# A change to a kernel

A Trainium2 kernel in raw Bass. Each change is traced through the code before it is run; then its result is given, and at the end why.

## The inputs

From the reference program:

~~~python
D_MODEL = 2048
BATCH = 1
SEQ = 512
DEPTH = 2
DEC_BATCH = 1
DEC_SEQ = 32
PAST_LEN = 256
CHUNK = 64
QBLOCK = 128
HEAD_DIM = 128
GROUP_W = D_MODEL // 4
H_FOX = GROUP_W // HEAD_DIM
H_BAND = GROUP_W // HEAD_DIM
H_SWA_Q = GROUP_W // HEAD_DIM
H_SWA_KV = H_SWA_Q // 2
H_MEM = 4
MEM_HD = GROUP_W // H_MEM
N_MEM = 256
BAND_PREV = 8
BAND_CTX = BAND_PREV * CHUNK
SWA_WINDOW = 128
SWA_PREV = SWA_WINDOW // CHUNK
REL_CLIP = 128
ROPE_THETA = 10000.0
LN_EPS = 1e-5
FORGET_BIAS_INIT = 3.0
NEG_INF = -1e30
ALPHA = (2 * DEPTH) ** 0.25
BETA = (8 * DEPTH) ** -0.25
FOX_W = H_FOX * HEAD_DIM
BAND_W = H_BAND * HEAD_DIM
SWA_Q_W = H_SWA_Q * HEAD_DIM
SWA_KV_W = H_SWA_KV * HEAD_DIM
MEM_W = H_MEM * MEM_HD
IN_SIZES = (FOX_W, FOX_W, FOX_W, H_FOX, BAND_W, BAND_W, BAND_W, SWA_Q_W, SWA_KV_W, SWA_KV_W, MEM_W, D_MODEL)
IN_TOTAL = sum(IN_SIZES)
kernel_name = 'hybrid_streaming_encoder_step'
~~~

The reference program's inputs, by name, type and shape:

~~~text
x_prompt: float32 [1, 512, 2048]
x_sample: float32 [1, 32, 2048]
cache_fox_k: float32 [2, 1, 256, 4, 128]
cache_fox_v: float32 [2, 1, 256, 4, 128]
cache_fox_logf: float32 [2, 1, 256, 4]
cache_band_k: float32 [2, 1, 256, 4, 128]
cache_band_v: float32 [2, 1, 256, 4, 128]
cache_swa_k: float32 [2, 1, 128, 2, 128]
cache_swa_v: float32 [2, 1, 128, 2, 128]
cache_mem_k: float32 [2, 1, 256, 4, 128]
cache_mem_v: float32 [2, 1, 256, 4, 128]
mem_prompt: float32 [1, 256, 2048]
ln_in_g: float32 [2048]
ln_in_b: float32 [2048]
w_in: float32 [2, 2048, 6660]
b_f: float32 [2, 4]
rel_bias: float32 [2, 4, 257]
sinks: float32 [2, 4]
w_mem_kv: float32 [2, 2048, 1024]
w_out: float32 [2, 2048, 2048]
ln_g: float32 [2, 2048]
ln_b: float32 [2, 2048]
~~~

## The kernel

This version passes the check below. Parts that the changes do not touch are left out, as marked.

~~~python
from contextlib import ExitStack
from itertools import count
import concourse.bass as bass
from concourse import mybir
ALU = mybir.AluOpType
ACT = mybir.ActivationFunctionType
F32 = mybir.dt.float32
F32R = mybir.dt.float32r
AX_X = mybir.AxisListType.X
P = 128
DM = 2048
KC = DM // P
SEQ, DEC, PAST = 512, 32, 256
TOK = SEQ + DEC
HALF = TOK // 2
DEPTH = 2
NMEM = 256
HD = 128
GH = 4
HEADS = 4 * GH
ALPHA = (2 * DEPTH) ** 0.25
EPS = 1e-5
SCALE = HD ** -0.5
NEG = -1e30
RELW = SEQ + P
TILES = [(i * P, P) for i in range(SEQ // P)] + [(SEQ, DEC)]
NT = len(TILES)
MEM_TILES = 2 * GH
HEAD_TILES = 4
PAIR_TILES = 10
PAIRS = 2
# ... lines 32 to 35 left out
LT = O0 + KC
V_UNITS = 2 * GH + PAIRS
K_LOADS = 2 * GH + PAIRS + GH
Q_SPLITS = 3 * GH
class Group:
    def __init__(self, blocks, cached, own, place, sink=False):
        self.blocks, self.cached, self.own, self.place, self.sink = blocks, cached, own, place, sink
        self.width = [P * len(b) for b in blocks] + [P * cached + own]
        self.at = [sum(w + 1 for w in self.width[:i]) for i in range(NT)]
        self.order = [i for _, _, i in place]
CAUSAL = [list(range(i + 1)) for i in range(4)]
FOX = Group(CAUSAL, 2, DEC, [(1, 0, 2), (1, 384, 0), (2, 0, 1), (0, 0, 3), (3, 0, 4)])
BAND = Group(CAUSAL, 2, DEC, [(1, 0, 2), (1, 384, 0), (2, 0, 1), (0, 0, 3), (3, 0, 4)])
SWA = Group([[0], [0, 1], [1, 2], [2, 3]], 1, DEC, [(0, 0, 1), (0, 256, 2), (1, 0, 3), (1, 256, 0), (2, 0, 4)], sink=True)
MEM = Group([[0, 1]] * 4, 2, 0, [(0, 0, 0), (0, 256, 1), (1, 0, 2), (1, 256, 3), (2, 0, 4)])
SW = sum(w + 1 for w in FOX.width)
PTW = 10 * P + 3 * DEC
LN_PLAN = [("mem", 0), ("mem", 1), ("stat", 0), ("mem", 2), ("mem", 3), ("mem", 4), ("mem", 5), ("mv", 4),
           ("mem", 6), ("mv", 5), ("mem", 7), ("mv", 6), ("forget", 0), ("mv", 7)]
NORMED_DVE = {3: 3, 4: 3, 5: 3, 6: 3, 7: 4}
NORMED_ACT = {4: 3, 5: 3, 6: 3, 7: 3}
SHARE = [c for c in range(KC) if c % 4 == 3]
LAST_SHARE = [c for c in range(KC) if c % 3 == 2]
LOW_SHARE = [(0, 1, 2, 3, 4, 5, 8, 11, 14), (0, 3, 6, 9, 12, 15)]
NQ = 4
def own(eng, *values):
    out = []
    for v in values:
        if isinstance(v, int):
            out.append(v)
            continue
        reg = eng.alloc_register(f"held{next(REGISTER_NUMBER)}")
        eng.reg_mov(reg, v)
        out.append(eng.snap(reg, min_val=0, max_val=v.max_val))
    return out
REGISTER_NUMBER = count()
class Chain:
    def __init__(self, eng, sem):
        self.eng, self.sem, self.base, self.k = eng, sem, 0, 0
    def start(self, base):
        self.base, self.k = own(self.eng, base)[0], 0
    def step(self, ins):
        ins.then_inc(self.sem, 1)
        self.k += 1
    def wait(self):
        self.eng.wait_ge(self.sem, self.base + self.k)
    def link(self, ins):
        self.step(ins)
        self.wait()
def encoder_step(nc, wt, wff, bff, x_t, mem_t, fox_k, fox_v, fox_logf, band_k, band_v, swa_k, swa_v, mem_k, mem_v,
                 rel_pad, sinks, ln_gt, ln_bt, ident_d, causal_d, swa_mask_d, cos_d, sin_d,
                 y_o, fk_o, fv_o, fl_o, bk_o, bv_o, sk_o, sv_o, mk_o, mv_o):
    with ExitStack() as ctx:
        top = [nc.sbuf_base]
        top[0] += -top[0] % 64
        def sb_at(name, shape, off, dt=F32):
            return nc.alloc_sbuf_tensor_at(name, shape, dt, offset=off)
        def sb(name, shape, dt=F32):
            size = 4
            for s in shape[1:]:
                size *= s
            off = top[0]
            top[0] += size + -size % 64
            return sb_at(name, shape, off, dt)
        def sem(name):
            return ctx.enter_context(nc.semaphore(name))
        GB = ctx.enter_context(nc.psum_tensor("GB", [P, 4, 512], F32))
        AB = ctx.enter_context(nc.psum_tensor("AB", [P, 4, 512], F32))
        XH = sb("XH", [P, KC, TOK], F32R)
        XL = sb("XL", [P, KC, TOK], F32R)
        OY = sb("OY", [P, KC, TOK])
        WR = sb("WR", [P, 2, KC, P])
        WH = sb("WH", [P, 2, KC, P], F32R)
        WL = sb("WL", [P, 2, KC, P], F32R)
        lnb_at = top[0]
        LNB = sb("LNB", [P, 5, TOK])
        ones = sb("ones", [P, P])
        arena = top[0]
        MTH = sb("MTH", [P, KC, NMEM], F32R)
        MTR = sb_at("MTR", [P, KC, NMEM], top[0])
        MTL = sb("MTL", [P, KC, NMEM], F32R)
        arena_end, top[0] = top[0], arena
        KT = sb("KT", [P, TOK])
        QT = sb("QT", [P, TOK])
        VT = sb("VT", [P, TOK])
        ES = sb("ES", [P, TOK])
        GA = sb("GA", [P, TOK])
        V = sb("V", [P, NT, HD])
        S = sb("S", [P, SW])
        PT = sb("PT", [P, PTW])
        KTC = sb("KTC", [P, PAST])
        VC = sb("VC", [P, 2, HD])
        BI = sb("BI", [P, SEQ + PAST + DEC])
        BD = sb("BD", [P, TOK])
        assert top[0] <= arena_end, (top[0], arena_end)
        top[0] = arena_end
        MT = sb_at("MT", [P, 2, NMEM], top[0])
        MVN = sb_at("MVN", [P, 2, NMEM], top[0] + 8 * NMEM)
        XR = sb("XR", [P, 2, TOK])
# ... lines 135 to 143 left out
        WFR = sb("WFR", [P, DEPTH * KC, GH])
        WFF = sb("WFF", [P, KC, 2 * GH], F32R)
        CL = sb("CL", [GH, DEPTH * PAST])
# ... lines 147 to 151 left out
        SPL = sb_at("SPL", [P, 5, TOK], lnb_at, F32R)
        KH, KL, QH, QL, KCH, KCL = (SPL[:, 0, :], SPL[:, 1, :], SPL[:, 2, :], SPL[:, 3, :], SPL[:, 4, 0:PAST],
                                    SPL[:, 4, PAST:2 * PAST])
        SUM1, SUM2, SHIFT, SQ = LNB[:, 0, :], LNB[:, 1, :], LNB[:, 2, :], [LNB[:, 3, :], LNB[:, 4, :]]
        RSTD, NMR, VE, SCR = LNB[:, 0, :], LNB[:, 1, :], LNB[:, 3, :], LNB[:, 4, :]
        NR = LNB[0:GH, 0:2, :].rearrange("p s c -> p (s c)")[:, 0:SEQ + PAST + DEC]
        LF, T1 = LNB[0:GH, 3, :], LNB[0:GH, 4, :]
        x_res = nc.dram_tensor("x_res", (KC, P, TOK), F32, kind="Internal").ap()
        nc_rows = nc.dram_tensor("nc_rows", (GH, SEQ + PAST + DEC), F32, kind="Internal").ap()
        rel_rows = nc.dram_tensor("rel_rows", (DEPTH * GH, P, RELW), F32, kind="Internal").ap()
# ... lines 162 to 166 left out
        raw = [sem("raw0"), sem("raw1")]
        ld_mem = [sem(f"ld_mem{p}") for p in range(NQ)]
# ... lines 169 to 177 left out
        o_mv = [sem("o_mv0"), sem("o_mv1")]
        o_x = sem("o_x")
        o_fl = sem("o_fl")
        o_rows = sem("o_rows")
        o_y = sem("o_y")
        hi = sem("hi")
        lo = sem("lo")
        zd = sem("zd")
        zf = [sem("zf0"), sem("zf1")]
        m_hi = sem("m_hi")
        m_lo = sem("m_lo")
        mu0 = sem("mu0")
        sh = sem("sh")
        zero = sem("zero")
        cen = sem("cen")
        sqr = sem("sqr")
        sm1 = sem("sm1")
        sm2 = sem("sm2")
        st = sem("st")
        m2 = sem("m2")
# ... lines 198 to 243 left out
        N_CONST = 11
        def z2(slot):
            return GB[:, 2 * slot:2 * slot + 2, 0:HALF]
        def split2(t):
            return t.rearrange("p (h c) -> p h c", h=2)
        def normed(r, c):
            share = LAST_SHARE if isinstance(r, int) else SHARE
            by_pool = c in share
            before = sum((k in share) == by_pool for k in range(c))
            each = len(SHARE) if by_pool else KC - len(SHARE)
            return n2[by_pool], r * each + before + 1
        def low_made(l, h, c):
            by_pool = c in LOW_SHARE[h]
            before = sum((k in LOW_SHARE[h]) == by_pool for k in range(c))
            each = len(LOW_SHARE[h]) if by_pool else KC - len(LOW_SHARE[h])
            return ol[h][by_pool], l * each + before + 1
        def make_low(eng, l, h, c):
            cols = slice(h * HALF, (h + 1) * HALF)
            by_pool = c in LOW_SHARE[h]
            eng.wait_ge(oh[h], l * KC + c + 1)
            eng.tensor_tensor(XL[:, c, cols], OY[:, c, cols], XH[:, c, cols].bitcast(F32), ALU.subtract) \
                .then_inc(ol[h][by_pool], 1)
        def pt_col(j):
            return PT[:, P * j:P * (j + 1)]
        def wait_apart(eng, sem, count):
            held, = own(eng, count)
            eng.wait_ge(s_one, 1)
            eng.wait_ge(sem, held)
        @block.sync
        def _(sp):
            sp.dma_start(WR[:, 0, :, :], wt[0]).then_inc(raw[0], 16)
            sp.dma_start(OY[:, 0, :], x_t[:, 0, :]).then_inc(s_x0, 16)
            def load_x(p):
                cs = slice(max(p * KC // NQ, 1), (p + 1) * KC // NQ)
                sp.dma_start(OY[:, cs, :], x_t[:, cs, :]).then_inc(s_x[p], 16)
            load_x(0)
            load_x(1)
            for p in range(NQ):
                cs = slice(p * KC // NQ, (p + 1) * KC // NQ)
                sp.dma_start(MTR[:, cs, :], mem_t[:, cs, :]).then_inc(ld_mem[p], 16)
            sp.dma_start(WR[:, 1, :, :], wt[1]).then_inc(raw[1], 16)
            load_x(2)
            load_x(3)
            for dst, src in ((ident, ident_d), (causal, causal_d), (swam, swa_mask_d), (cos, cos_d), (sin, sin_d),
                             (gT, ln_gt), (bT, ln_bt)):
                sp.dma_start(dst[:, :], src).then_inc(s_const, 16)
            sp.dma_start(snk[:, :], sinks.partition_broadcast(P)).then_inc(s_const, 16)
            sp.dma_start(bF[:, :], bff).then_inc(s_const, 16)
            sp.dma_start(WFR[:, :, :], wff).then_inc(s_const, 16)
            sp.dma_start(CL[:, :], fox_logf).then_inc(s_const, 16)
            with sp.Fori(1, DEPTH * LT // 2) as m:
                nc.cur_bb.disable_value_cache()
                for s in range(2):
                    sp.wait_ge(lo, m * 2 + s - 1)
                    sp.dma_start(WR[:, s, :, :], wt[m * 2 + s]).then_inc(raw[s], 16)
            sp.wait_ge(lo, DEPTH * LT)
            for s in range(2):
                sp.sem_inc(raw[s], 16)
            for c in range(0, KC, 2):
                sp.wait_ge(nx, DEPTH * KC + c + 2)
                sp.dma_start(y_o[c:c + 2].rearrange("c p t -> p c t"), OY[:, c:c + 2, :]).then_inc(o_y, 16)
            sp.wait_ge(o_y, 16 * (KC // 2))
        @block.tensor
        def _(pe):
            def gemm_half(n, s, hf, free, split):
                if hf == 0:
                    pe.wait_ge(lo, n + 1)
                    pe.wait_ge(zf[s], free)
                for k in range(KC):
                    if split is not None:
                        pe.wait_ge(*low_made(split, hf, k))
                    for i, (w, x) in enumerate(((WH, XH), (WL, XH), (WH, XL))):
# ... lines 316 to 318 left out
                if hf == 1:
                    mm.then_inc(zd, 1)
            def gemm(n, m, j, hf=None, split=None):
                for h in (range(2) if hf is None else [hf]):
                    gemm_half(n + j, j % 2, h, m + j // 2, split)
            def scores(g, u, fl=None):
                if g is FOX:
                    pe.wait_ge(flr, fl)
                for j, (b, col, i) in enumerate(g.place):
# ... lines 328 to 342 left out
                    if j == len(g.place) - 1 or g.place[j + 1][0] != b:
                        mm.then_inc(sc[b], 1)
            def turn_probs(g, u):
                pe.wait_ge(pr, 5 * u + 5)
                j = 0
                blocks = [(i, b) for i in range(4) for b in range(len(g.blocks[i]))]
                for j, (i, b) in enumerate(blocks):
                    at = g.at[i] + P * b
                    mm = pe.transpose(AB[:, j // 4, P * (j % 4):P * (j % 4 + 1)], S[:, at:at + P], ident[:, :])
                    if j in (3, 7) or (j == len(blocks) - 1 and j < 7):
                        mm.then_inc(pt, 1)
                for b in range(g.cached):
                    mm = pe.transpose(AB[:, 2, 256 + DEC * b:256 + DEC * (b + 1)],
# ... lines 356 to 360 left out
            def turn_v(m):
                pe.wait_ge(zf[0], m)
                mm = pe.transpose(AB[0:DEC, 2, 352:352 + P], VT[:, SEQ:TOK], ident[:, :])
                mm.then_inc(pt, 1)
                for i in range(4):
                    mm = pe.transpose(AB[:, 3, P * i:P * (i + 1)], VT[:, P * i:P * (i + 1)], ident[:, :])
                mm.then_inc(vt, 1)
            def mix(g, u, kl, vu=None, dm=None):
                pe.wait_ge(pte, 3 * u + 3)
# ... lines 370 to 376 left out
                for i in range(4):
                    for b, kb in enumerate(g.blocks[i]):
                        mm = pe.matmul(AB[:, 3, P * i:P * (i + 1)], V[:, kb, :], pt_col(j),
                                       start=(b == 0), stop=(b == len(g.blocks[i]) - 1))
                        j += 1
                mm.then_inc(pv, 1)
                for b in range(g.cached):
                    mm = pe.matmul(AB[:, 2, 0:DEC], VC[:, b, :], PT[:, 10 * P + DEC * b:10 * P + DEC * (b + 1)],
                                   start=(b == 0), stop=(b == g.cached - 1 and not g.own))
                if g.own:
                    mm = pe.matmul(AB[:, 2, 0:DEC], V[0:DEC, 4, :], PT[0:DEC, 10 * P + 2 * DEC:10 * P + 3 * DEC],
                                   start=False, stop=True)
                mm.then_inc(pv, 1)
            def head(g, n, m, u, kl, vu, fl):
                n, m, u, kl, vu, fl = own(pe, n, m, u, kl, vu, fl)
# ... lines 392 to 441 left out
            def mean_of_first():
                for h in range(2):
                    mm = pe.matmul(AB[:, h, 0:HALF], ones[:, :], OY[:, 0, h * HALF:(h + 1) * HALF],
                                   start=True, stop=True)
                mm.then_inc(mu0, 1)
            def statistics(r):
                pe.wait_ge(sm1, KC * (r + 1) + 1)
                pe.wait_ge(sm2, KC * (r + 1) + 2)
                for i, total in enumerate((SUM1, SUM2)):
                    for h in range(2):
                        mm = pe.matmul(AB[:, 2 * i + h, 0:HALF], ones[:, :], total[:, h * HALF:(h + 1) * HALF],
                                       start=True, stop=True)
                mm.then_inc(st, 1)
            def mem_tile(l, j):
                s, n = j % 2, l * LT + j
                pe.wait_ge(lo, n + 1)
                pe.wait_ge(zf[s], l * (LT // 2) + j // 2 + 1)
                for k in range(KC):
                    if j == 0 and k % (KC // NQ) == 0:
                        pe.wait_ge(m_lo, NQ * l + k // (KC // NQ) + 1)
                    for i, (w, x) in enumerate(((WH, MTH), (WL, MTH), (WH, MTL))):
                        mm = pe.matmul(GB[:, 2 * s, 0:NMEM], w[:, s, k, :], x[:, k, :],
                                       start=(k == 0 and i == 0), stop=(k == KC - 1 and i == 2))
                mm.then_inc(zd, 1)
            pe.wait_ge(s_one, 1)
            pe.wait_ge(s_x0, 16)
            mean_of_first()
            with pe.Fori(0, DEPTH) as layer:
                nc.cur_bb.disable_value_cache()
                l, = own(pe, layer)
                for kind, i in LN_PLAN:
                    if kind == "mem":
                        mem_tile(l, i)
                    elif kind == "stat":
                        statistics(l)
                    elif kind == "forget":
                        pe.wait_ge(ffl, l + 1)
                        for k in range(KC):
                            pe.wait_ge(xl, KC * l + k + 1)
                            for h in range(2):
                                for i, (w, x) in enumerate(((0, XH), (GH, XH), (0, XL))):
                                    mm = pe.matmul(AB[0:GH, h, 0:HALF], WFF[:, k, w:w + GH],
                                                   x[:, k, h * HALF:(h + 1) * HALF],
                                                   start=(k == 0 and i == 0), stop=(k == KC - 1 and i == 2))
                        mm.then_inc(ffd, 1)
                    else:
                        f = i - GH
                        pe.wait_ge(tf, l * GH + max(f, 1))
                        pe.wait_ge(zf[i % 2], l * (LT // 2) + i // 2 + 2)
                        if f == 0:
                            pe.wait_ge(s_const, 16 * N_CONST)
                        for c in range(2):
                            mm = pe.transpose(GB[:, 1 + 2 * (f % 2), P * c:P * (c + 1)],
                                              MT[:, i % 2, P * c:P * (c + 1)], ident[:, :])
                        mm.then_inc(to, 1)
                pe.wait_ge(tf, (l + 1) * GH + 1)
                l, = own(pe, layer)
# ... lines 499 to 520 left out
        def _(act):
            chain = Chain(act, c_al)
            def w_hi(n, s, m):
                act.wait_ge(raw[s], 16 * m)
                act.copy(WH[:, s, :, :], WR[:, s, :, :]).then_inc(hi, 1)
            def tile_done(n, m, j, ahead=True):
                act.wait_ge(zd, n + j + 2)
                if ahead:
                    w_hi(n + j + 2, j % 2, m + j // 2 + 1)
            def exps(g, u, kl=None):
                for j, i in enumerate(g.order):
                    act.wait_ge(mk, 5 * u + j + 1)
                    r, w = TILES[i][1], g.width[i] + g.sink
                    s = S[0:r, g.at[i]:g.at[i] + w]
                    act.activation(s, s, ACT.Exp, bias=nmx[0:r, i:i + 1],
                                   accum_out=esum[0:r, i:i + 1]).then_inc(ex, 1)
            def take_v(vu):
                act.wait_ge(vt, vu + 1)
                act.copy(V[:, 0:4, :], AB[:, 3, :].rearrange("p (b d) -> p b d", b=4)).then_inc(ve, 1)
            def take_o(u, c):
                act.wait_ge(pv, 2 * u + 3)
                act.copy(OY[:, c, 0:SEQ], AB[:, 3, :]).then_inc(oe, 1)
                act.wait_ge(pv, 2 * u + 4)
                act.copy(OY[:, c, SEQ:TOK], AB[:, 2, 0:DEC]).then_inc(oe, 1)
            def gate_exp(s, u):
                act.wait_ge(gd, u + 1)
                act.activation(split2(ES[:, :]), z2(s), ACT.Exp, scale=-1.0).then_inc(eg, 1)
            def take_v_tile(vu):
                act.wait_ge(o_v, 16 * (vu + 1))
                act.copy(split2(VT[:, :]), z2(0)).then_inc(zf[0], 1)
            def k_hi(kl, w, cached):
                act.copy(KH[:, 0:w], KT[:, 0:w])
                act.wait_ge(ld_kc, 16 * (kl + 1))
                act.copy(KCH[:, 0:P * cached], KTC[:, 0:P * cached]).then_inc(kh, 1)
            def head(g, n, m, u, vu, kl, c, rows):
                n, m, u, vu, kl = own(act, n, m, u, vu, kl)
# ... lines 557 to 562 left out
                act.copy(split2(KH), z2(0))
                act.copy(split2(KT[:, :]), z2(0)).then_inc(zf[0], 1)
                act.wait_ge(ld_kc, 16 * (kl + 1))
                act.copy(KCH, KTC[:, :]).then_inc(kh, 1)
                tile_done(n, m, 1)
                act.mul(split2(QH), z2(1), SCALE).then_inc(qh, 1)
# ... lines 569 to 575 left out
            def pair(n, m, u, vu, kl, dm, j):
# ... lines 577 to 603 left out
                exps(MEM, u + 3)
                tile_done(n, m, 7)
                gate_exp(1, u + 1)
                tile_done(n, m, 8)
                gate_exp(0, u + 2)
                take_o(u + 3, 3 * GH + 1 + j * 2)
                tile_done(n, m, 9, ahead=False)
                gate_exp(1, u + 3)
            def mem_load():
                for p in range(NQ):
                    cs = slice(p * KC // NQ, (p + 1) * KC // NQ)
                    act.dma_start(MTR[:, cs, :], mem_t[:, cs, :]).then_inc(ld_mem[p], 16)
            def mem_hi(r):
                for p in range(NQ):
                    cs = slice(p * KC // NQ, (p + 1) * KC // NQ)
                    act.wait_ge(ld_mem[p], 16 * (r + 1))
                    act.copy(MTH[:, cs, :], MTR[:, cs, :]).then_inc(m_hi, 1)
            def take_shift(r):
                act.wait_ge(mu0, r + 1)
                act.mul(split2(SHIFT), AB[:, 0:2, 0:HALF], KC).then_inc(sh, 1)
            def square(r, c, s):
                act.wait_ge(cen, r * KC + c + 1)
                act.wait_ge(sm2, r * KC + c + 1)
                act.activation(SQ[s], OY[:, c, :], ACT.Square).then_inc(sqr, 1)
            def seed(r):
                act.wait_ge(st, r + 1)
                act.activation(split2(SCR), AB[:, 0:2, 0:HALF], ACT.Square).then_inc(m2, 1)
                act.wait_ge(vr, r + 1)
                chain.link(act.activation(SCR, VE, ACT.Ln))
                act.activation(RSTD, SCR, ACT.Exp, scale=-0.5).then_inc(sd, 1)
            def affine(r, c):
                act.wait_ge(*normed(r, c))
                at = r * KC + c
                act.activation(OY[:, c, :], OY[:, c, :], ACT.Identity, bias=bT[:, bass.ds(at, 1)],
                               scale=gT[:, bass.ds(at, 1)]).then_inc(nx, 1)
            def x_hi(l, c):
                affine(l, c)
                act.wait_ge(nx, l * KC + c + 1)
                act.copy(XH[:, c, :], OY[:, c, :]).then_inc(xh, 1)
                if (c + 1) % (KC // NQ) == 0:
                    cs = slice(c + 1 - KC // NQ, c + 1)
                    act.dma_start(x_res[cs].rearrange("c p t -> p c t"), OY[:, cs, :]).then_inc(o_x, 16)
            def mem_done(l, j):
                n, s = l * LT + j, j % 2
                act.wait_ge(zd, n + 2)
                if j < MEM_TILES - 1:
                    w_hi(n + 2, s, l * (LT // 2) + j // 2 + 2)
                if j >= 2:
                    if j - 2 < GH:
                        act.wait_ge(o_mk[s], 16 * (l * (GH // 2) + (j - 2) // 2 + 1))
                    else:
                        act.wait_ge(to, l * GH + j - 2 - GH + 1)
                act.copy(MT[:, s, :], GB[:, 2 * s, 0:NMEM]).then_inc(zf[s], 1)
                if j < GH:
                    act.wait_ge(zf[s], l * (LT // 2) + j // 2 + 2)
                    act.dma_start(mk_o[l, j], MT[:, s, :]).then_inc(o_mk[s], 16)
            w_hi(0, 0, 1)
            take_shift(0)
            for p in range(NQ):
                if p == 1:
                    mem_hi(0)
                if p == 2:
                    w_hi(1, 1, 1)
                with act.Fori(p * KC // NQ // 2, (p + 1) * KC // NQ // 2) as q:
                    nc.cur_bb.disable_value_cache()
                    for s in range(2):
                        square(0, q * 2 + s, s)
            act.wait_ge(s_const, 16 * N_CONST)
            with act.Fori(0, DEPTH) as layer:
                nc.cur_bb.disable_value_cache()
                l, = own(act, layer)
                chain.start(l * 2)
                act.copy(WFF[:, :, 0:GH], WFR[:, bass.ds(l * KC, KC), :]).then_inc(ffh, 1)
                c = 0
                for kind, i in LN_PLAN:
                    if kind == "stat":
                        seed(l)
                    elif kind == "mem":
                        for _ in range(NORMED_ACT.get(i, 0)):
                            x_hi(l, c)
                            c += 1
                        mem_done(l, i)
# ... lines 686 to 691 left out
                l, = own(act, layer)
                act.wait_ge(o_x, 16 * NQ * (l + 1))
                for gi, (g, first) in enumerate(((FOX, A0), (BAND, B0))):
                    with act.Fori(0, GH) as h:
# ... lines 696 to 706 left out
                for h in range(2):
# ... lines 708 to 710 left out
                    for c in range(KC):
                        if h == 0 and c == KC - 1:
                            act.wait_ge(gd, HEADS * (l + 1) + 1)
                        act.copy(XH[:, c, cols], OY[:, c, cols]).then_inc(oh[h], 1)
                act.wait_ge(o_k, 16 * (V_UNITS * (l + 1) + 1))
                act.wait_ge(o_v, 16 * (V_UNITS * (l + 1) + 1))
                mem_load()
                r, = own(act, layer + 1)
                tile_done(n, m, 0)
                take_shift(r)
                tile_done(n, m, 1)
                act.wait_ge(o_fl, 16 * r)
                square(r, 0, 0)
                square(r, 1, 1)
                mem_hi(r)
                with act.Fori(1, KC // 2 - 1) as q:
                    nc.cur_bb.disable_value_cache()
                    for s in range(2):
                        tile_done(n + q * 2, m + q, s)
                        square(r, q * 2 + s, s)
                tile_done(n + KC - 2, m + KC // 2 - 1, 0)
                square(r, KC - 2, 0)
                square(r, KC - 1, 1)
                w_hi(n + KC + 1, 1, m + KC // 2)
            chain.start(DEPTH * 2)
            seed(DEPTH)
            for c in range(KC):
                affine(DEPTH, c)
            for s in range(2):
                act.wait_ge(o_mk[s], 16 * (GH // 2) * DEPTH)
        @block.vector
        def _(dve):
            chain = Chain(dve, c_dl)
            def w_lo(n, s):
                dve.wait_ge(hi, n + 1)
                dve.tensor_tensor(WL[:, s, :, :], WR[:, s, :, :], WH[:, s, :, :].bitcast(F32),
                                  ALU.subtract).then_inc(lo, 1)
            def soft_in(g, u, l=None, j=None, k=0):
                if g is FOX:
                    dve.wait_ge(bdr, 2 * (l * GH + j + 1))
                if g is BAND:
                    dve.wait_ge(bmr, l * GH + j + 1)
                for b, col, i in g.place:
                    t0, r = TILES[i]
                    w, at = g.width[i], g.at[i]
                    dve.wait_ge(sc[b], (l * 2 * GH + (GH if g is BAND else 0) + j if b == 3 else u) + 1)
                    src, dst = AB[0:r, b, col:col + w], S[0:r, at:at + w]
                    def add(c0, c1, bias, ):
                        chain.step(dve.tensor_tensor(dst[:, c0:c1], src[:, c0:c1], bias, ALU.add))
# ... lines 760 to 785 left out
            def soft_out(g, u):
                dve.wait_ge(ex, 5 * u + 5)
                chain.link(dve.reciprocal(rsum[:, 0:NT], esum[:, 0:NT]))
                for i in g.order:
                    r, w = TILES[i][1], g.width[i]
                    s = S[0:r, g.at[i]:g.at[i] + w]
                    dve.tensor_scalar(s, s, rsum[0:r, i:i + 1], None, ALU.mult).then_inc(pr, 1)
# ... lines 793 to 807 left out
            def gate(s, u, c, zf_n):
                dve.wait_ge(eg, u + 1)
                chain.link(dve.tensor_scalar(ES[:, :], ES[:, :], 1.0, None, ALU.add))
                chain.link(dve.reciprocal(ES[:, :], ES[:, :]))
                dve.tensor_tensor(split2(GA[:, :]), z2(s), split2(ES[:, :]), ALU.mult).then_inc(zf[s], 1)
                dve.wait_ge(zf[s], zf_n)
                dve.wait_ge(oe, 2 * u + 4)
                dve.tensor_tensor(OY[:, c, :], OY[:, c, :], GA[:, :], ALU.mult).then_inc(gd, 1)
            def rope(s, dst, sw, k_before=None):
# ... lines 817 to 827 left out
                else:
                    chain.link(add)
                    chain.link(dve.tensor_copy(QH, dst[:, :]))
                    dve.tensor_tensor(QL, dst[:, :], QH.bitcast(F32), ALU.subtract).then_inc(zf[s], 1)
            def k_lo(kl, w, cached):
                dve.wait_ge(kh, kl + 1)
                dve.tensor_tensor(KL[:, 0:w], KT[:, 0:w], KH[:, 0:w].bitcast(F32), ALU.subtract)
                dve.tensor_tensor(KCL[:, 0:P * cached], KTC[:, 0:P * cached], KCH[:, 0:P * cached].bitcast(F32),
                                  ALU.subtract).then_inc(k_low, 1)
            def q_lo(s, qn):
                dve.wait_ge(qh, qn + 1)
                dve.scalar_tensor_tensor(split2(QL), z2(s), SCALE, split2(QH.bitcast(F32)), ALU.mult, ALU.subtract) \
                    .then_inc(zf[s], 1)
            def head(g, n, m, u, vu, kl, l, h, c):
                n, m, u, vu, kl, l = own(dve, n, m, u, vu, kl, l)
                w_lo(n + 1, 1)
                w_lo(n + 2, 0)
                k_lo(kl, TOK, g.cached)
                q_lo(1, l * Q_SPLITS + (GH if g is BAND else 0) + h)
                w_lo(n + 3, 1)
                soft_in(g, u, l, h)
                soft_out(g, u)
                w_lo(n + 4, 0)
                take_probs(g, u, vu)
                gate(1, u, c, m + 2)
            def pair(n, m, u, vu, kl, l, j):
                n, m, u, vu, kl, l = own(dve, n, m, u, vu, kl, l)
                qn = l * Q_SPLITS + 2 * GH + j * 2
                w_lo(n + 1, 1)
                dve.wait_ge(zd, n + 2)
                dve.wait_ge(gd, u + 1)
                rope(0, KT, GA, vu)
                w_lo(n + 2, 0)
                k_lo(kl, TOK, SWA.cached)
                dve.wait_ge(zd, n + 3)
                rope(1, QT, ES)
                w_lo(n + 3, 1)
# ... lines 865 to 867 left out
                take_probs(SWA, u, vu)
                dve.wait_ge(zd, n + 5)
                rope(1, QT, ES)
                w_lo(n + 5, 1)
# ... lines 872 to 880 left out
                soft_out(MEM, u + 2)
                k_lo(kl + 2, NMEM, MEM.cached)
                take_probs(MEM, u + 2)
                w_lo(n + 8, 0)
                gate(0, u, 2 * GH + j * 2, m + 4)
                soft_in(MEM, u + 3)
                soft_out(MEM, u + 3)
                w_lo(n + 9, 1)
                gate(1, u + 1, 2 * GH + 1 + j * 2, m + 4)
                take_probs(MEM, u + 3)
                w_lo(n + 10, 0)
                gate(0, u + 2, 3 * GH + j * 2, m + 5)
                gate(1, u + 3, 3 * GH + 1 + j * 2, m + 5)
            def mem_lo(r):
                for p in range(NQ):
                    cs = slice(p * KC // NQ, (p + 1) * KC // NQ)
                    dve.wait_ge(m_hi, NQ * r + p + 1)
                    dve.tensor_tensor(MTL[:, cs, :], MTR[:, cs, :], MTH[:, cs, :].bitcast(F32), ALU.subtract) \
                        .then_inc(m_lo, 1)
            def shift(r, c):
                centre(c)
                add_up(r, c)
            def centre(c):
                dve.tensor_tensor(OY[:, c, :], OY[:, c, :], SHIFT, ALU.subtract).then_inc(cen, 1)
            def add_up(r, c):
                dve.wait_ge(cen, r * KC + c + 1)
                dve.wait_ge(sm1, r * KC + c + 1)
                dve.tensor_tensor(SUM1, SUM1, OY[:, c, :], ALU.add).then_inc(sm1, 1)
            def rstd(r):
                mean, mean_sq = AB[:, 0:2, 0:HALF], AB[:, 2:4, 0:HALF]
                dve.wait_ge(m2, r + 1)
                dve.scalar_tensor_tensor(split2(VE), mean_sq, EPS, split2(SCR), ALU.add, ALU.subtract).then_inc(vr, 1)
                dve.wait_ge(sd, r + 1)
                chain.link(dve.scalar_tensor_tensor(SCR, RSTD, -0.5, VE, ALU.mult, ALU.mult))
                chain.link(dve.tensor_tensor(SCR, SCR, RSTD, ALU.mult))
                chain.link(dve.scalar_tensor_tensor(RSTD, SCR, 1.5, RSTD, ALU.add, ALU.mult))
                dve.scalar_tensor_tensor(split2(NMR), mean, -1.0, split2(RSTD), ALU.mult, ALU.mult).then_inc(bs, 1)
            def normalise(r, c):
                dve.tensor_tensor(OY[:, c, :], OY[:, c, :], RSTD, ALU.mult).then_inc(n1, 1)
                if c not in SHARE or r is None:
                    dve.wait_ge(n1, DEPTH * KC + n1_last.index(c) + 1 if r is None else r * KC + c + 1)
                    if c == 0:
                        dve.wait_ge(bs, (DEPTH if r is None else r) + 1)
                    dve.tensor_tensor(OY[:, c, :], OY[:, c, :], NMR, ALU.add).then_inc(n2[0], 1)
            n1_last = [c for c in range(KC) if c not in LAST_SHARE]
            def take_turned(l, f):
                dve.wait_ge(to, l * GH + f + 1)
                dve.wait_ge(o_mv[f % 2], 16 * (l * (GH // 2) + f // 2 + 1))
                dve.tensor_copy(MVN[:, f % 2, :], GB[:, 1 + 2 * (f % 2), 0:NMEM]).then_inc(tf, 1)
            dve.memset(esum[:, :], 1.0)
            for released, count in ((zd, 1), (zf[0], 1), (zf[1], 1), (tf, 1), (gd, 1), (oe, 2), (pv, 2), (sm1, 1),
                                    (sm2, 2)):
                dve.sem_inc(released, count)
            dve.memset(one[:, :], 1.0)
            dve.memset(ones[:, :], 1.0 / DM).then_inc(s_one, 1)
            dve.wait_ge(s_one, 1)
            w_lo(0, 0)
            dve.wait_ge(zero, 1)
            dve.wait_ge(sh, 1)
            for step, p in (("centre", 0), ("centre", 1), ("mem", 0), ("weights", 1), ("centre", 2), ("centre", 3)):
                if step == "mem":
                    mem_lo(0)
                    continue
                if step == "weights":
                    w_lo(1, 1)
                    continue
                dve.wait_ge(s_x[p], 16)
                with dve.Fori(p * KC // NQ // 2, (p + 1) * KC // NQ // 2) as q:
                    nc.cur_bb.disable_value_cache()
                    for s in range(2):
                        centre(q * 2 + s)
            dve.wait_ge(cen, KC)
            dve.tensor_reduce(SUM1, OY[:, :, :].rearrange("p c t -> p t c"), AX_X, ALU.add).then_inc(sm1, KC)
            dve.wait_ge(s_const, 16 * N_CONST)
            with dve.Fori(0, DEPTH) as layer:
                nc.cur_bb.disable_value_cache()
                l, = own(dve, layer)
                chain.sem = c_dl
                chain.start(l * CH["ln"])
                dve.wait_ge(ffh, l + 1)
                dve.tensor_tensor(WFF[:, :, GH:2 * GH], WFR[:, bass.ds(l * KC, KC), :], WFF[:, :, 0:GH].bitcast(F32),
                                  ALU.subtract).then_inc(ffl, 1)
                c = 0
                for kind, i in LN_PLAN:
                    if kind == "stat":
                        rstd(l)
                    elif kind == "mem":
                        for _ in range(NORMED_DVE.get(i, 0)):
                            normalise(l, c)
                            c += 1
                        if i < MEM_TILES - 1:
                            w_lo(l * LT + i + 2, i % 2)
                    elif kind == "mv":
                        take_turned(l, i - GH)
                assert chain.k == CH["ln"], ("ln", chain.k)
                chain.sem = c_df
                chain.start(l * CH["ff"])
                dve.wait_ge(ffd, l + 1)
                bf = bF[:, bass.ds(l, 1)]
                chain.link(dve.tensor_scalar(split2(LF), AB[0:GH, 0:2, 0:HALF], bf, None, ALU.add))
                dve.scalar_tensor_tensor(T1, LF, -1.0, LF, ALU.mult, ALU.max).then_inc(ffa, 1)
                dve.wait_ge(ffe, l + 1)
                dve.scalar_tensor_tensor(LF, LF, 0.0, T1, ALU.min, ALU.subtract).then_inc(flr, 1)
                dve.wait_ge(flr, l + 1)
                unit = one[0:GH, 0:1]
# ... lines 986 to 990 left out
                dve.tensor_tensor_scan(NR[:, SEQ + PAST:], unit.broadcast_to([GH, DEC]), LF[:, SEQ:TOK],
                                       NR[:, SEQ + PAST - 1:SEQ + PAST], ALU.mult, ALU.subtract).then_inc(ncr, 1)
                assert chain.k == CH["ff"], ("ff", chain.k)
                l, = own(dve, layer)
# ... lines 995 to 1016 left out
                def residual(c, s, count, xr):
                    dve.wait_ge(zd, count + 1)
                    dve.wait_ge(ld_xr[s], xr)
                    dve.scalar_tensor_tensor(split2(OY[:, c, :]), split2(XR[:, s, :]), ALPHA, z2(s),
                                             ALU.mult, ALU.add).then_inc(zf[s], 1)
                def summed(c, s, q):
                    residual(c, s, n + c + 1, 16 * (l * (KC // 2) + q + 1))
                    dve.wait_ge(zf[s], m + q + 1)
                    shift(r, c)
                n, m = l * LT + O0, l * (LT // 2) + O0 // 2 + 1
                r, = own(dve, layer + 1)
                w_lo(n + 2, 0)
                residual(0, 0, n + 1, 16 * (l * (KC // 2) + 1))
                w_lo(n + 3, 1)
                dve.wait_ge(zero, l + 2)
                dve.wait_ge(sh, l + 2)
                dve.wait_ge(zf[0], m + 1)
                shift(r, 0)
                summed(1, 1, 0)
                mem_lo(l + 1)
                with dve.Fori(1, KC // 2 - 1) as q:
                    nc.cur_bb.disable_value_cache()
                    for s in range(2):
                        w_lo(n + q * 2 + s + 2, s)
                        summed(q * 2 + s, s, q)
                summed(KC - 2, 0, KC // 2 - 1)
                w_lo(n + KC, 0)
                summed(KC - 1, 1, KC // 2 - 1)
                w_lo(n + KC + 1, 1)
            chain.sem = c_dl
            chain.start(DEPTH * CH["ln"])
            rstd(DEPTH)
            for c in n1_last:
                normalise(None, c)
        @block.gpsimd
        def _(pool):
            def sum_up(r, c, s):
                pool.wait_ge(sqr, r * KC + c + 1)
                pool.wait_ge(sm2, r * KC + c + 2)
                pool.tensor_tensor(SUM2, SUM2, SQ[s], ALU.add).then_inc(sm2, 1)
            def less_mean(r, c):
                if r is not None:
                    pool.wait_ge(n1, r * KC + c + 1)
                pool.tensor_tensor(OY[:, c, :], OY[:, c, :], NMR, ALU.add).then_inc(n2[1], 1)
            def x_lo(l, c):
                pool.wait_ge(xh, l * KC + c + 1)
                pool.tensor_tensor(XL[:, c, :], OY[:, c, :], XH[:, c, :].bitcast(F32), ALU.subtract).then_inc(xl, 1)
            pool.memset(LNB[:, 0:2, :], 0.0).then_inc(zero, 1)
            pool.wait_ge(zero, 1)
# ... lines 1066 to 1075 left out
            with pool.Fori(0, DEPTH) as layer:
# ... lines 1077 to 1096 left out
                for s in range(2):
                    pool.wait_ge(o_mk[s], 16 * (GH // 2) * (l + 1))
                    pool.wait_ge(o_mv[s], 16 * ((GH // 2) * (l + 1) + 1))
                wait_apart(pool, o_x, 16 * NQ * (l + 1))
                for s in range(2):
                    pool.dma_start(XR[:, s, :], x_res[s]).then_inc(ld_xr[s], 16)
# ... lines 1103 to 1133 left out
                with pool.Fori(0, PAIRS) as j:
# ... lines 1135 to 1144 left out
                    for k in range(2):
                        pool.wait_ge(sc[2], u + k + 2)
                        wait_apart(pool, o_k, 16 * (vu + 2))
                        pool.dma_start(KT[:, 0:NMEM], mk_o[l, j * 2 + k]).then_inc(ld_km, 16)
                        pool.dma_start(KTC[:, :], mem_k[l, j * 2 + k]).then_inc(ld_kc, 16)
                        wait_apart(pool, pv, 2 * (u + k + 3))
# ... lines 1151 to 1157 left out
                def load_residual(q, s):
                    wait_apart(pool, zf[s], l * (LT // 2) + O0 // 2 + q + 1)
                    pool.dma_start(XR[:, s, :], x_res[q * 2 + s]).then_inc(ld_xr[s], 16)
                with pool.Fori(0, KC // 2 - 1) as q:
# ... lines 1162 to 1173 left out
CH = {"ln": 3, "ff": 3, "fox": 12, "band": 8, "pair": 58}
_OUTS = [(KC, P, TOK), ((DEPTH, GH, P, TOK)), ((DEPTH, GH, P, TOK)), ((DEPTH, GH, TOK)),
         ((DEPTH, GH, P, TOK)), ((DEPTH, GH, P, TOK)), ((DEPTH, PAIRS, P, P + DEC)), ((DEPTH, PAIRS, P, P + DEC)),
         ((DEPTH, GH, P, NMEM)), ((DEPTH, GH, P, 2, HD))]
def kernel(**inputs):
# ... lines 1179 to 1183 left out
    def cols(w, c, n=P):
        return w[:, c:c + n].reshape(KC, P, n).transpose(1, 0, 2)
# ... lines 1186 to 1206 left out
    def keys(x):
        return x[:, 0].transpose(0, 2, 3, 1)
    def values(x):
        d, _, n, h, f = x.shape
        return x[:, 0].reshape(d, n // P, P, h, f).transpose(0, 3, 2, 1, 4)
# ... lines 1212 to 1222 left out
    ahead = np.arange(2 * P)[None, :] // 64 - r[:, None] // 64
# ... lines 1224 to 1243 left out
    for name, v in arrays.items():
        v = np.ascontiguousarray(v, dtype=f32)
        feed[f"in_{name}"] = v
        args.append(nc.dram_tensor(f"in_{name}", v.shape, F32, kind="ExternalInput").ap())
    for i, shape in enumerate(_OUTS):
        args.append(nc.dram_tensor(f"out_{i}", shape, F32, kind="ExternalOutput").ap())
    encoder_step(nc, *args)
    res = run(nc, [feed], core_ids=[0]).results[0]
    y, fk_, fv_, fl_, bk_, bv_, sk_, sv_, mk_, mv_ = (res[f"out_{i}"] for i in range(len(_OUTS)))
    def heads(x, lo, hi):
        return np.ascontiguousarray(x[:, :, :, lo:hi].transpose(0, 3, 1, 2)[:, None])
    def logf(lo, hi):
        return np.ascontiguousarray(fl_[:, :, lo:hi].transpose(0, 2, 1)[:, None])
    mem_v = np.ascontiguousarray(mv_.transpose(0, 3, 2, 1, 4).reshape(DEPTH, NMEM, GH, HD)[:, None])
# ... lines 1258 to 1267 left out
~~~

## The check

Each version is built for the chip and then run in the instruction-level simulator with its race detector on. The run must end, and the outputs must be finite and agree with the reference within bounds. A version can fail by a data race, a semaphore race, a deadlock, NaN or inf, wrong values, a read of memory that it has not written, or a refusal by the build. The simulator fills memory that was never written with NaN and refuses most reads of bytes that still belong to an earlier tile.

## Change 1, to the kernel above

~~~diff
--- before.py
+++ after.py
@@ -111,9 +111,8 @@
         LNB = sb("LNB", [P, 5, TOK])
         ones = sb("ones", [P, P])
         arena = top[0]
-        MTH = sb("MTH", [P, KC, NMEM], F32R)
-        MTR = sb_at("MTR", [P, KC, NMEM], top[0])
-        MTL = sb("MTL", [P, KC, NMEM], F32R)
+        top[0] += 4 * KC * NMEM
+        MTR = sb("MTR", [P, KC, NMEM])
         arena_end, top[0] = top[0], arena
         KT = sb("KT", [P, TOK])
         QT = sb("QT", [P, TOK])
@@ -184,8 +183,6 @@
         lo = sem("lo")
         zd = sem("zd")
         zf = [sem("zf0"), sem("zf1")]
-        m_hi = sem("m_hi")
-        m_lo = sem("m_lo")
         mu0 = sem("mu0")
         sh = sem("sh")
         zero = sem("zero")
@@ -291,14 +288,21 @@
             sp.dma_start(bF[:, :], bff).then_inc(s_const, 16)
             sp.dma_start(WFR[:, :, :], wff).then_inc(s_const, 16)
             sp.dma_start(CL[:, :], fox_logf).then_inc(s_const, 16)
-            with sp.Fori(1, DEPTH * LT // 2) as m:
-                nc.cur_bb.disable_value_cache()
-                for s in range(2):
-                    sp.wait_ge(lo, m * 2 + s - 1)
-                    sp.dma_start(WR[:, s, :, :], wt[m * 2 + s]).then_inc(raw[s], 16)
-            sp.wait_ge(lo, DEPTH * LT)
-            for s in range(2):
-                sp.sem_inc(raw[s], 16)
+            def load_weights(first, last, released):
+                with sp.Fori(first, last) as m:
+                    nc.cur_bb.disable_value_cache()
+                    for s in range(2):
+                        if released is zd:
+                            sp.wait_ge(zd, m * 2 + s)
+                        else:
+                            sp.wait_ge(lo, m * 2 + s - 1)
+                        sp.dma_start(WR[:, s, :, :], wt[m * 2 + s]).then_inc(raw[s], 16)
+            for l in range(DEPTH):
+                at = l * LT // 2
+                if l:
+                    load_weights(at, at + 1, lo)
+                load_weights(at + 1, at + 1 + MEM_TILES // 2, zd)
+                load_weights(at + 1 + MEM_TILES // 2, at + LT // 2, lo)
             for c in range(0, KC, 2):
                 sp.wait_ge(nx, DEPTH * KC + c + 2)
                 sp.dma_start(y_o[c:c + 2].rearrange("c p t -> p c t"), OY[:, c:c + 2, :]).then_inc(o_y, 16)
@@ -453,15 +457,14 @@
                                        start=True, stop=True)
                 mm.then_inc(st, 1)
             def mem_tile(l, j):
-                s, n = j % 2, l * LT + j
-                pe.wait_ge(lo, n + 1)
+                s = j % 2
+                pe.wait_ge(raw[s], l * (16 * LT // 2) + 16 * (j // 2 + 1))
                 pe.wait_ge(zf[s], l * (LT // 2) + j // 2 + 1)
                 for k in range(KC):
                     if j == 0 and k % (KC // NQ) == 0:
-                        pe.wait_ge(m_lo, NQ * l + k // (KC // NQ) + 1)
-                    for i, (w, x) in enumerate(((WH, MTH), (WL, MTH), (WH, MTL))):
-                        mm = pe.matmul(GB[:, 2 * s, 0:NMEM], w[:, s, k, :], x[:, k, :],
-                                       start=(k == 0 and i == 0), stop=(k == KC - 1 and i == 2))
+                        pe.wait_ge(ld_mem[k // (KC // NQ)], l * 16 + 16)
+                    mm = pe.matmul(GB[:, 2 * s, 0:NMEM], WR[:, s, k, :], MTR[:, k, :], start=(k == 0),
+                                   stop=(k == KC - 1))
                 mm.then_inc(zd, 1)
             pe.wait_ge(s_one, 1)
             pe.wait_ge(s_x0, 16)
@@ -613,11 +616,6 @@
                 for p in range(NQ):
                     cs = slice(p * KC // NQ, (p + 1) * KC // NQ)
                     act.dma_start(MTR[:, cs, :], mem_t[:, cs, :]).then_inc(ld_mem[p], 16)
-            def mem_hi(r):
-                for p in range(NQ):
-                    cs = slice(p * KC // NQ, (p + 1) * KC // NQ)
-                    act.wait_ge(ld_mem[p], 16 * (r + 1))
-                    act.copy(MTH[:, cs, :], MTR[:, cs, :]).then_inc(m_hi, 1)
             def take_shift(r):
                 act.wait_ge(mu0, r + 1)
                 act.mul(split2(SHIFT), AB[:, 0:2, 0:HALF], KC).then_inc(sh, 1)
@@ -646,7 +644,7 @@
             def mem_done(l, j):
                 n, s = l * LT + j, j % 2
                 act.wait_ge(zd, n + 2)
-                if j < MEM_TILES - 1:
+                if j == MEM_TILES - 2:
                     w_hi(n + 2, s, l * (LT // 2) + j // 2 + 2)
                 if j >= 2:
                     if j - 2 < GH:
@@ -657,13 +655,8 @@
                 if j < GH:
                     act.wait_ge(zf[s], l * (LT // 2) + j // 2 + 2)
                     act.dma_start(mk_o[l, j], MT[:, s, :]).then_inc(o_mk[s], 16)
-            w_hi(0, 0, 1)
             take_shift(0)
             for p in range(NQ):
-                if p == 1:
-                    mem_hi(0)
-                if p == 2:
-                    w_hi(1, 1, 1)
                 with act.Fori(p * KC // NQ // 2, (p + 1) * KC // NQ // 2) as q:
                     nc.cur_bb.disable_value_cache()
                     for s in range(2):
@@ -673,6 +666,7 @@
                 nc.cur_bb.disable_value_cache()
                 l, = own(act, layer)
                 chain.start(l * 2)
+                act.sem_inc(hi, MEM_TILES)
                 act.copy(WFF[:, :, 0:GH], WFR[:, bass.ds(l * KC, KC), :]).then_inc(ffh, 1)
                 c = 0
                 for kind, i in LN_PLAN:
@@ -722,16 +716,14 @@
                 act.wait_ge(o_fl, 16 * r)
                 square(r, 0, 0)
                 square(r, 1, 1)
-                mem_hi(r)
                 with act.Fori(1, KC // 2 - 1) as q:
                     nc.cur_bb.disable_value_cache()
                     for s in range(2):
                         tile_done(n + q * 2, m + q, s)
                         square(r, q * 2 + s, s)
-                tile_done(n + KC - 2, m + KC // 2 - 1, 0)
+                tile_done(n + KC - 2, m + KC // 2 - 1, 0, ahead=False)
                 square(r, KC - 2, 0)
                 square(r, KC - 1, 1)
-                w_hi(n + KC + 1, 1, m + KC // 2)
             chain.start(DEPTH * 2)
             seed(DEPTH)
             for c in range(KC):
@@ -891,12 +883,6 @@
                 w_lo(n + 10, 0)
                 gate(0, u + 2, 3 * GH + j * 2, m + 5)
                 gate(1, u + 3, 3 * GH + 1 + j * 2, m + 5)
-            def mem_lo(r):
-                for p in range(NQ):
-                    cs = slice(p * KC // NQ, (p + 1) * KC // NQ)
-                    dve.wait_ge(m_hi, NQ * r + p + 1)
-                    dve.tensor_tensor(MTL[:, cs, :], MTR[:, cs, :], MTH[:, cs, :].bitcast(F32), ALU.subtract) \
-                        .then_inc(m_lo, 1)
             def shift(r, c):
                 centre(c)
                 add_up(r, c)
@@ -934,16 +920,9 @@
             dve.memset(one[:, :], 1.0)
             dve.memset(ones[:, :], 1.0 / DM).then_inc(s_one, 1)
             dve.wait_ge(s_one, 1)
-            w_lo(0, 0)
             dve.wait_ge(zero, 1)
             dve.wait_ge(sh, 1)
-            for step, p in (("centre", 0), ("centre", 1), ("mem", 0), ("weights", 1), ("centre", 2), ("centre", 3)):
-                if step == "mem":
-                    mem_lo(0)
-                    continue
-                if step == "weights":
-                    w_lo(1, 1)
-                    continue
+            for p in range(NQ):
                 dve.wait_ge(s_x[p], 16)
                 with dve.Fori(p * KC // NQ // 2, (p + 1) * KC // NQ // 2) as q:
                     nc.cur_bb.disable_value_cache()
@@ -957,6 +936,7 @@
                 l, = own(dve, layer)
                 chain.sem = c_dl
                 chain.start(l * CH["ln"])
+                dve.sem_inc(lo, MEM_TILES)
                 dve.wait_ge(ffh, l + 1)
                 dve.tensor_tensor(WFF[:, :, GH:2 * GH], WFR[:, bass.ds(l * KC, KC), :], WFF[:, :, 0:GH].bitcast(F32),
                                   ALU.subtract).then_inc(ffl, 1)
@@ -968,7 +948,7 @@
                         for _ in range(NORMED_DVE.get(i, 0)):
                             normalise(l, c)
                             c += 1
-                        if i < MEM_TILES - 1:
+                        if i == MEM_TILES - 2:
                             w_lo(l * LT + i + 2, i % 2)
                     elif kind == "mv":
                         take_turned(l, i - GH)
@@ -1033,16 +1013,13 @@
                 dve.wait_ge(zf[0], m + 1)
                 shift(r, 0)
                 summed(1, 1, 0)
-                mem_lo(l + 1)
                 with dve.Fori(1, KC // 2 - 1) as q:
                     nc.cur_bb.disable_value_cache()
                     for s in range(2):
                         w_lo(n + q * 2 + s + 2, s)
                         summed(q * 2 + s, s, q)
                 summed(KC - 2, 0, KC // 2 - 1)
-                w_lo(n + KC, 0)
                 summed(KC - 1, 1, KC // 2 - 1)
-                w_lo(n + KC + 1, 1)
             chain.sem = c_dl
             chain.start(DEPTH * CH["ln"])
             rstd(DEPTH)
~~~

### Trace

1. Hunks in order.
- a. `MTH` and `MTL` are removed. `MTR` is allocated after a gap of `4*KC*NMEM` bytes.
- b. Semaphores `m_hi` and `m_lo` are removed.
- c. SP weight loads into `WR` wait on `zd` for eight tiles per layer and on `lo` otherwise. The tail `wait_ge(lo, DEPTH*LT)` and `sem_inc(raw[s], 16)` are removed.
- d. `mem_tile` issues one matmul per k from `WR` and `MTR`, waiting on `raw[s]` and `ld_mem`.
- e. `mem_hi` is removed.
- f. `mem_done` calls `w_hi` only at j=6.
- g. The prologue `w_hi` and `mem_hi` calls are removed.
- h. `act.sem_inc(hi, 8)` is added at the layer top.
- i. The ACT tail loses `mem_hi(r)` and two `w_hi` calls.
- j. `mem_lo` and the prologue `w_lo` calls are removed.
- k. `dve.sem_inc(lo, 8)` is added at the layer top.
- l. `w_lo` in the LN plan runs only at i=6. The DVE tail loses `mem_lo` and two `w_lo` calls.

2. Layout. The old `MTR` sat at arena+16384 and `MTL` aliased it. The new gap is 4·16·256 = 16384 bytes, so `MTR` keeps its address and `arena_end` stays at arena+32768. No other tensor moves.

3. Operands. `WR` and `MTR` are both F32 in SBUF. The output `GB[:, 2*s, 0:256]` is 256 fp32 columns, inside one bank. `statistics` already multiplies F32 `ones` by F32 `SUM1`. `start=(k == 0)` opens each group. `WR` is written by SP and `MTR` by SP or `mem_load`, both under those names. The weight tile and the product are the same as before, so the values hold.

4. `raw` counts. Tile n goes to slot n%2 and brings `raw[s]` to 16·(n//2+1). `mem_tile(l,j)` waits for l·8·LT + 16·(j//2+1), which matches tile l·LT+j. The loads cover m=1..4, then 5..LT/2−1, LT/2, LT/2+1..LT/2+4, and LT/2+5..LT−1. Each pair loads once. The removed tail increments served the last layer's `w_hi` of tiles 2LT and 2LT+1, and those calls are gone too.

5. Loads released by `zd`. `zd` starts at 1, so the end of tile n brings it to n+2. Loading tile t waits for `zd >= t`, which means tile t−2 has finished reading the slot.
- t=2 waits for 2 (mem tile 0).
- t=9 waits for 9 (mem tile 7).
- t=LT+2 waits for LT+2 (mem tile 0 of layer 1).

The increment is attached to the last matmul. The Trainium skill page "TensorE: Matmul & The Clock Gate" states that matmuls finish in program order. These overwrites are closed.

6. Totals of `hi` and `lo`. Layer 0 gets +8, then `w_hi(8)` at j=6 makes `hi` 9, and `w_lo(8,0)` waits for 9 and makes `lo` 9. The old condition `j < 7` also ended at tile 8, so later tiles are untouched. In the tail n = l·LT+O0. The loop's last trip (q=6, s=1) splits tile n+15, the layer's last tile. `lo` therefore ends layer 0 at LT, and the layer-1 increment lifts it to LT+8. The totals agree with every later wait.

7. Loads released by `lo`. Tile t waits for `lo >= t−1`, meant as `w_lo(t−2)`.
- t=10 waits for 9, which is `w_lo(8)`. Correct.
- t=LT waits for LT−1, which is `w_lo(LT−2)`. Correct.
- t=LT+1 waits for `lo >= LT`, meant as `w_lo(LT−1, 1)`, the last reader of `WR[:, 1]`.

Can another increment meet that third wait? The next increment in DVE program order is `dve.sem_inc(lo, MEM_TILES)`, which has no wait in front of it. After `w_lo(LT−1)` DVE runs `summed(13)`, `summed(14)` and `summed(15)`. Each holds `dve.wait_ge(zf[s], m+q+1)` on its own later `residual`, and `add_up` waits on `cen`. The Trainium skill page "PSUM — Partial Sum Buffer" gives the DVE queue as strict FIFO, and warns that sequencer increments are no completion signal. Here waits on later same-engine instructions lie between the two increments. On the chip `w_lo(LT−1)` has retired before the bump. No line waits on `lo >= LT` on DVE itself, so the order rests on FIFO retirement only.

8. The same question for `hi`. `w_lo(LT−1)` waits for `hi >= LT`. The next increment is `act.sem_inc(hi, 8)` of layer 1. Before it ACT runs `tile_done(n+14, ..., ahead=False)`, which waits on `zd`, and `square(r,15)`, which waits on `cen >= r·16+16`. That `cen` comes from DVE's `centre(15)`, issued after DVE passed the `hi` wait. The bump is ordered after both the wait and `w_hi(LT−1)`.

9. PE's wait on `lo`. `gemm_half` waits `lo >= n+1`. For tile LT−1 that is LT. DVE's bump follows `residual(15)`, which waits `zd >= n+17`, the end of that tile. PE has passed its wait by then. SP's wait of step 7 is unordered against the bump. It is first met by `w_lo(LT−1)`, and the value stays above it afterwards. A bump of 8 skips values LT+1..LT+7. Does any wait name them? The printed waits next ask for LT+9 (SP tile LT+10, PE tile LT+8, and `hi >= LT+9`). None falls inside the jump, and in layer 0 the first waits are likewise for 9.

10. `MTR` reload. In layer 0 SP loads it and PE waits `ld_mem >= 16`. For layer 1, `mem_load` follows `o_k` and `o_v` waits unchanged, and PE waits for 32. Earlier PE reads of `MTR` precede ACT's `mem_done(l,7)` wait on `zd`. The arena's next writers are unchanged in layer 0 and were already kept behind PE's reads of `MTL` at the same bytes. The pool lines for those writers are left out.

11. The last layer's `mem_load`. `mem_hi(r)` went away with four waits on `ld_mem[p]` and one on nothing else. `mem_lo` carried the `m_hi` waits. With l=1, `mem_load` still issues four DMAs that raise `ld_mem` to 48, and now no engine waits for 48. Does anything touch those bytes later? After the loop only `LNB`, `OY`, `AB`, `gT` and `bT` are used, all outside the arena. The increment from 32 to 48 is ordered behind PE's wait for 32 through `zd`. The DMAs are left without a completion wait at program end. The Trainium skill does not say how that is treated.

12. Cycles. `mem_done(l,6)` waits `zd >= n+2`, then `raw[0]` for tile 8. That load needs only `zd >= 8`. Tile LT loads after `w_lo(LT−2)`, which needs nothing from layer 1. `w_hi(8)` writes `WH[:,0]` after the `zd` wait, which also covers earlier gemm reads. DVE's `w_lo(8)` inherits that order through `hi`. The removed `w_lo(0,0)` and `w_hi(0,0,1)` held only `hi` and `raw` waits. No cycle appears. The bodies of `head` and `pair` are partly left out.

13. Weighing. Counts, slots and addresses agree, and no fault is certain on the printed lines. Two possible ones remain. The first is the bare `dve.sem_inc(lo, MEM_TILES)` beside SP's wait for `lo >= LT`, ordered only through DVE's own waits. The second is the final `mem_load` with no completion wait. The riskiest new access is the overwrite of `WR[:, s]` under PE's direct reads, closed by `sp.wait_ge(zd, m * 2 + s)`. The forecast is a pass, with a semaphore race as the nearest alternative.

Verdict before the run: it passes the check (chance of passing: 62 in 100).

### Result

The version failed with a semaphore race.

~~~text
SemaphoreRace: The program ends on core 0 but no engine of the core is ordered after these semaphore increments. Wait for each on core 0 before the program ends (a plain Pool drain also waits for Pool's own DMAs):
  semaphore $109 ld_mem0: Activation (I-5578) (incremented it to 48)
  semaphore $110 ld_mem1: Activation (I-5579) (incremented it to 48)
  semaphore $111 ld_mem2: Activation (I-5580) (incremented it to 48)
  semaphore $112 ld_mem3: Activation (I-5581) (incremented it to 48)
~~~

## Trying a fix

Step 11 found it: `$109` to `$112` are `ld_mem0` to `ld_mem3`, raised to 48 by the last `mem_load`. A wait for 48 on each is missing; the end of the Activation program, beside its `o_mk` waits, is outside the layer loop and delays no tile.

~~~diff
--- before.py
+++ after.py
@@ -731,4 +731,6 @@
             for s in range(2):
                 act.wait_ge(o_mk[s], 16 * (GH // 2) * DEPTH)
+            for p in range(NQ):
+                act.wait_ge(ld_mem[p], 16 * (DEPTH + 1))
         @block.vector
         def _(dve):
~~~

Each `ld_mem[p]` receives 16 from SP and 16 from `mem_load` in each of two layers, so 48 is reached and is the total. The four waits order Activation after every listed increment and hold up no other engine. The message names only these four semaphores. The remaining risk is a fault that the report hid, chiefly wrong values, since the outputs are compared after the run ends. A pass is much the likelier. Chance of passing: 90 in 100.

The patched version passed the check.

The pass confirms that the missing waits for 48 were the only fault the check reported, and that the outputs hold. The patched version was not run on a chip. The patch cures the fault: it waits for the last loads, adds no wait inside the layer loop and keeps the whole change. It keeps a last load that nothing reads. No hunk of the change was tested alone.

## Why change 1 failed

The rule comes from the message: before the program ends, some engine must be ordered after each DMA's semaphore increment. Before the change, `mem_load()` was followed by `mem_hi(r)`, which held `act.wait_ge(ld_mem[p], 16 * (r + 1))`, and the last layer's r=2 covered the final load. The Trainium skill page "DMA: Bandwidth & Descriptors" states that the full increment means that the data has landed. No printed line reads `MTR` after that load.

The trace in hindsight. Step 11 reached the cause: "now no engine waits for 48". Step 13 then filed it as only a possible fault, although it was certain on every schedule. The forecast of a pass assumed that an unread load needs no wait. The printed code pointed the other way: `sp.wait_ge(o_y, 16 * (KC // 2))` and the closing `act.wait_ge(o_mk[s], ...)` wait out final DMAs.

The possible fault that step 13 named first, the bare `dve.sem_inc(lo, MEM_TILES)`, stands in the patched version, which passes. Step 7's "the order rests on FIFO retirement only" is too weak. PE's last tile of the layer waits for `lo >= LT`, its end raises `zd`, and `residual(15)` waits for that `zd` before the bump. The bump is therefore ordered after the increments that SP's wait counted. For a `>=` wait such as SP's, an uncounted increment ordered in that way is safe, even if it is not ordered after the wait itself.

Step 11's "one on nothing else" names no wait: `mem_hi` held exactly four per call. Its list of what is used after the loop is short by `ones`: `seed(DEPTH)` waits for `st >= DEPTH + 1`, and `statistics`, which raises `st`, reads `ones`. That tensor also lies outside the arena, so the conclusion stands.

Step 3's "The weight tile and the product are the same as before" is too strong. The old tile summed three products of split parts and left out the product of `WL` and `MTL`; the new one multiplies the F32 operands in one matmul. That the outputs stay within the bounds is shown by the run of the patched version.

To carry over. When a change removes a wait on a semaphore that DMAs raise, count the semaphore to its last increment, through the last loop trip, and check that some engine is still ordered after each DMA's increment before the program ends. This holds for a prefetch issued on the last trip even if nothing reads its data. By the message, a plain Pool drain also waits for Pool's own DMAs; these loads were issued by Activation.
